# A change to a kernel

A Trainium2 kernel in raw Bass. Each change is traced through the code before it is run; then its result is given, and at the end why.

## The inputs

From the reference program:

~~~python
D_MODEL = 1024
BATCH = 1
SEQ = 512
DEPTH = 2
N_MEM = 256
RMS_EPS = 1e-6
N_SUBNORMS = 6
ML_HEADS = 4
ML_QK_DIM = D_MODEL // 2 // ML_HEADS
ML_V_DIM = D_MODEL // ML_HEADS
ML_CHUNK = 64
ML_GATE_CAP = 15.0
ML_IN_WIDTH = 2 * ML_HEADS * ML_QK_DIM + 2 * D_MODEL + 2 * ML_HEADS
SB_HEADS = 16
SB_HEAD_DIM = D_MODEL // SB_HEADS
SB_BLOCK = 128
XA_HEADS = 4
XA_HEAD_DIM = D_MODEL // XA_HEADS
D_FF = -(-8 * D_MODEL // (3 * 256)) * 256
N_ML_LAYERS = (DEPTH + 1) // 2
N_SB_LAYERS = DEPTH // 2
DEPTH_2 = 1
N_META = 16
HGRN_HEAD_V = 128
HGRN_WIDTH = D_MODEL // 2
HGRN_HEADS = HGRN_WIDTH // HGRN_HEAD_V
HGRN_EXPAND = 128
HGRN_KDIM = HGRN_HEADS * HGRN_EXPAND
CHUNK = 64
POOL_WINDOWS = (2, 4, 8, 16)
POOL_GROUPS = len(POOL_WINDOWS)
POOL_WIDTH = D_MODEL // 2
POOL_GROUP_DIM = POOL_WIDTH // POOL_GROUPS
D_FF_2 = 2816
CONV_WIDTH = 3
EPS = 1e-6
LOG_FLOOR = 1e-30
SPLITS = (HGRN_KDIM, HGRN_KDIM, HGRN_WIDTH, HGRN_WIDTH, POOL_WIDTH, D_MODEL, D_MODEL)
def setup_inputs(seed=0):
    out = dict(first_inputs(seed))
    for name, value in second_inputs(seed + 1).items():
        if name != "x":
            out[name + "_2"] = value
    return out
def setup_inputs(seed=0):
    import zlib
    import numpy as np
    out = dict(_drawn_inputs(seed))
    spreads = {}
    factors = {'ml_head_gain': 2.762,
     'meta_tokens_2': 2.862,
     'mix_norm_post_2': 3.044,
     'hgrn_out_norm_2': 5.481,
     'pool_scale_2': 4.024,
     'ffn_norm_post_2': 3.34,
     'ffn_conv_b_2': 8.0}
    for name, (base, spread) in spreads.items():
        noise = np.random.default_rng([zlib.crc32(name.encode()), seed]).standard_normal(out[name].shape)
        drawn = base * np.exp(spread * noise) if base else spread * noise
        out[name] = __import__('jax').numpy.asarray(drawn.astype(out[name].dtype))
    for name, factor in factors.items():
        out[name] = (out[name] * factor).astype(out[name].dtype)
    return out
~~~

## The kernel

This version passes the check below. Parts that the changes do not touch are left out, as marked.

~~~python
from contextlib import ExitStack
import numpy as np
import concourse.bass as bass
from concourse import mybir
from concourse.alu_op_type import AluOpType as ALU
F32 = mybir.dt.float32
F32R = mybir.dt.float32r
I32 = mybir.dt.int32
ACT = mybir.ActivationFunctionType
AX = mybir.AxisListType
P = 128
D = 1024
DT = D // P
S = 512
# ... lines 15 to 40 left out
HALF_VEC = {"hg_out": 0, "pool_scale": 1, "lower": 2}
# ... lines 42 to 59 left out
    def at(self, n):
        return self.sem, n
# ... lines 62 to 64 left out
        self.at = -(-nc.sbuf_base // 64) * 64
    def place(self, name, shape, dt=F32, over=None):
        size = 4 * int(np.prod(shape[1:]))
        at = self.at if over is None else over
# ... lines 69 to 122 left out
    at, before = 0, []
# ... lines 124 to 135 left out
def build(nc, units, xT, memT, vecs_d, gates_w, gates_b, pool_w, conv_d, consts_d, masks_d, out):
    assert units.shape[0] == UNITS
    ctx = ExitStack()
    with ctx:
# ... lines 140 to 173 left out
        ps = ctx.enter_context(nc.psum_tensor("ps", [P, 8, 512], F32))
# ... lines 175 to 256 left out
        low = vecs[:, len(VEC) * DT + 4 * HALF_VEC["lower"]:len(VEC) * DT + 4 * HALF_VEC["lower"] + 4]
# ... lines 258 to 266 left out
        act_own, dve_own, pool_own = sem("act_own"), sem("dve_own"), sem("pool_own")
# ... lines 268 to 277 left out
        sb_split, sb_c, sb_ab, sb_lo_at, sb_a0, sb_a = (
# ... lines 279 to 313 left out
        def tensor_engine():
# ... lines 315 to 549 left out
                    pe.wait_ge(*xa_p.at(4 * l + h + 1))
                    for n in range(2):
                        await_empty([4 + n])
                        for b in range(4):
                            ins = pe.transpose(ps[:, 4 + n, b * P:(b + 1) * P], Pn[:, 4 * (h % 2) + b, n * P:(n + 1) * P], ident)
                        ins.then_inc(*full[4 + n].up())
                        holds(("xa_pT", l, h, n), [4 + n], full[4 + n].now())
                def times_v(h):
                    for n in range(2):
                        pe.wait_ge(*emptied_at["xa_pT", l, h, n])
                    for n in range(2):
                        await_empty([6 + n])
                        for b in range(2):
                            ins = pe.matmul(ps[:, 6 + n, :], xa_v[:, b, h * XA_D + n * P:h * XA_D + (n + 1) * P], pT[:, 2 * (h % 2) + b, :],
                                            start=b == 0, stop=b == 1)
                        ins.then_inc(*full[6 + n].up())
                        holds(("xa_o", l, h, n), [6 + n], full[6 + n].now())
                scores(0)
                scores(1)
                turned(0)
                scores(2)
                turned(1)
                times_v(0)
                scores(3)
                turned(2)
                times_v(1)
                turned(3)
                times_v(2)
                times_v(3)
                arrive = {2 * h + n: emptied_at["xa_o", l, h, n] for h in range(XA_H) for n in range(2)}
                for o in range(DT - LAST[p + 1]):
                    output(f"xa_o{l}", o, SQUARE, u_rhs, ONE, four(o), arrive if o == 0 else None)
                last_outputs(p + 1, f"xa_o{l}", SQUARE, u_rhs, four, {6: 7, 7: 6})
            def ffn(i):
                n, p = (2, 5, 7)[i], (2, 5, 7)[i]
                if i < 2:
                    half_head(n, f"up{i}", wide, 3)
                    outputs(f"up{i}", PAIRS, u_rhs, ONE, wide, 3, 4)
                    norm_mean(n)
                    outputs(f"up{i}", PAIRS, u_rhs, ONE, wide, 4)
                else:
                    part_of = lambda o: ONE if o % 2 else GATE_PARTS
                    half_head(n, "up2", conv_banks, 3, part_of)
                    for o in range(3, 2 * FT):
                        output("up2", o, PAIRS, u_rhs, part_of(o), conv_banks(o))
                        if o == 3:
                            norm_mean(n)
                pe.wait_ge(*hid_lo_at.at(FT * i + FT - 2))
                arrive = {FT - 2: hid_lo_at.at(FT * i + FT - 1), FT - 1: hid_lo_at.at(FT * i + FT)}
                for o in range(DT - LAST[p]):
                    output(f"down{i}", o, DOWN, hid_rhs, WIDE, four(o), arrive if o == 0 else None)
                last_outputs(p, f"down{i}", DOWN, hid_cols, four, {7: 7})
                if i == 2:
                    half_mean(p, 1)
            def stick_breaking():
                half_head(3, "sb_q", wide, 3)
                outputs("sb_q", SQUARE, u_rhs, ONE, wide, 3, 4)
                norm_mean(3)
                outputs("sb_q", SQUARE, u_rhs, ONE, wide, 4)
                outputs("sb_k", SQUARE, u_rhs, ONE, lambda o: wide(o + 2))
                columns("sb", rstd[:, XS], 4, 0)
                def z(h, i):
                    R = slice(64 * h, 64 * h + 64)
                    products = ((sb_k_hi(i), sb_q_hi(i)), (sb_k_hi(i), sb_q_lo[:, i, :]), (sb_k_lo[:, i, :], sb_q_hi(i)))
                    if h == 0:
                        pe.wait_ge(*sb_split.at(4 + i + 1 if i < 4 else 2 * i + 2))
                    for n, blocks in enumerate(((3, 1, 2), (0,))):
                        if i:
                            pe.wait_ge(*(sb_a0, sb_a)[n].at(2 * (i - 1) + h + 1))
                        for b in blocks:
                            for at, (k_, q_) in enumerate(products):
                                pe.matmul(block(h, b), k_[R, b * P:(b + 1) * P], q_[R, b * P:S],
                                          start=b != 1 and at == 0, stop=False, skip_group_check=True)
                        for b in ((1, 2), (0,))[n]:
                            fill_ = sb_fill[:, 0:2 * P] if b == 1 else sb_fill[:, P:3 * P]
                            at = 3 * 512 * h + SB_PS[3 if b == 1 else b]
                            ins = pe.matmul(flat[:, at:at + 2 * P], ident_r, fill_, start=False, stop=False, skip_group_check=True)
                        ins.then_inc(*full[3 * h].up())
                        ready_at["sb_z", 2 * i + h, n] = full[3 * h].now()
                def sums(h, i):
                    at = 2 * i + h
                    pe.wait_ge(*sb_lo_at.at(2 * at + 1))
                    for b in (3, 2, 1, 0):
                        for j in range(3, b, -1):
                            for part in (sp_hi, sp_lo):
                                pe.matmul(block(h, b, (j - b) * P), neg_ones, part[:, h, SB_AT[j]:SB_AT[j] + S - j * P],
                                          start=False, stop=False, skip_group_check=True)
                        if b == 0:
                            pe.wait_ge(*sb_lo_at.at(2 * at + 2))
                        for part in (sp_hi, sp_lo):
                            ins = pe.matmul(block(h, b), neg_suffix, part[:, h, SB_AT[b]:SB_AT[b] + S - b * P],
                                            start=False, stop=part is sp_lo, skip_group_check=True)
                        if b < 2:
                            ins.then_inc(*full[3 * h + 1].up())
                            ready_at["sb_sums", at, 1 - b] = full[3 * h + 1].now()
                def mixed(o, k0, k1):
                    await_empty(four(o))
                    for k in range(k0, k1):
                        pe.wait_ge(*o_lo_at.at(8 + k + 1))
                        ins = tile(UNIT["sb_out"] + o, k, k, u_rhs, ONE, four(o), k == 0, k == UT - 1)
                    if k1 == UT:
                        ins.then_inc(*unit_done.up())
                        holds(("sb_out", o), four(o), unit_done.at(UNIT["sb_out"] + o + 1))
                def times_v(i):
                    pe.wait_ge(*sb_a.at(2 * i + 2))
                    if i >= 2:
                        pe.wait_ge(*o_lo_at.at(8 + i - 1))
                    for b in range(4):
                        for h in range(2):
                            ins = pe.matmul(ps[64 * h:64 * h + 64, 6 + i % 2, b * P:S], sb_v[:, b, i * P + 64 * h:i * P + 64 * h + 64],
                                            aT_of(h, i)[:, SB_AT[b]:SB_AT[b] + S - b * P], start=b == 0, stop=b == 3, skip_group_check=True)
                    ins.then_inc(*full[6 + i % 2].up())
                    ready_at["sb_av", i] = full[6 + i % 2].now()
                def first_scores():
                    await_empty([0, 1, 2])
                    pe.wait_ge(*sb_c.at(1))
                    z(0, 0)
                by_token("sb_v", u_tok, 4, [(3, first_scores)], lambda g, b: 4 - g + b)
                sums(0, 0)
                await_empty([3, 4, 5])
                z(1, 0)
                await_empty([6, 7])
                for i in range(SB_H // 2):
                    more = i + 1 < SB_H // 2
                    if i:
                        sums(0, i)
                    if more:
                        z(0, i + 1)
                    if i:
                        times_v(i - 1)
                    if not more:
                        pe.wait_ge(*sb_a.at(2 * i + 1))
                        mixed(0, 0, UT - 2)
                    sums(1, i)
                    if more:
                        z(1, i + 1)
                mixed(1, 0, UT - 2)
                mixed(2, 0, UT - 2)
                times_v(SB_H // 2 - 1)
                for k in (UT - 2, UT - 1):
                    for o in range(3):
                        mixed(o, k, k + 1)
                outputs("sb_out", SQUARE, u_rhs, ONE, four, 3)
            filled = [0]
            def fill(count):
                for at in range(filled[0], min(filled[0] + count, FILLERS * 6 * UT)):
                    o, half, k, n = at // (6 * UT), at // (3 * UT) % 2, at // 3 % UT, at % 3
                    u, bank, (c0, c1) = UNIT["mix_in"] + FIRST_FILLER + o, 6 + half, TWO[half]
                    if k == 0 and n == 0:
                        await_empty([bank])
                        if half == 0:
                            await_weights(u, 1)
                    w, r = ((w_hi[:, u % RING], u_hi), (w_hi[:, u % RING], u_lo), (w_lo[:, u % LAND], u_hi))[n]
                    ins = pe.matmul(ps[:, bank, 0:c1 - c0], w[:, k * P:(k + 1) * P], r[:, k, c0:c1],
                                    start=k == 0 and n == 0, stop=k == UT - 1 and n == 2)
                    if k == UT - 1 and n == 2:
                        if half == 0:
                            ins.then_inc(*full[bank].up())
                            holds(("fill", o, half), [bank], full[bank].now())
                        else:
                            ins.then_inc(*unit_done.up())
                            holds(("fill", o, half), [bank], unit_done.at(u + 1))
                    filled[0] = at + 1
            def hgrn(n_pass, nt, T, first):
                of_tile = lambda v, h, c: v[:, (h * nt + c) * T:(h * nt + c + 1) * T]
                levels = [B for B in LEVELS if B <= T]
# ... lines 716 to 812 left out
        def scalar_engine():
# ... lines 814 to 1019 left out
            def attend_memory(l):
# ... lines 1021 to 1041 left out
                def exponential(h):
                    j, B0 = h % 2, banks_at["xa_s", l, h][0]
                    act.wait_ge(*xa_max.at(4 * l + h + 1))
                    if h >= 2:
                        act.wait_ge(*ready_at["xa_pT", l, h - 2, 1])
                    for b in range(4):
                        ins = act.activation(Pn[:, 4 * j + b, :], ps[:, B0 + b // 2, (b % 2) * MEM:(b % 2 + 1) * MEM], ACT.Exp,
                                             bias=mx[:, 4 * j + b:4 * j + b + 1], scale=scale, accum_out=sm[:, 4 * j + b:4 * j + b + 1])
                    ins.then_inc(*emptied_by["xa_s", l, h])
# ... lines 1051 to 1059 left out
                exponential(0)
                exponential(1)
                weights_copy(0)
                exponential(2)
                weights_copy(1)
                out_hi(0)
                exponential(3)
                weights_copy(2)
                out_hi(1)
                weights_copy(3)
                out_hi(2)
                out_hi(3)
                out_and_norm(3 * l + 1, f"xa_o{l}", SQUARE, y_mix, ONE, f"up{l}")
            def ffn(i):
                n, p = (2, 5, 7)[i], (2, 5, 7)[i]
                norm_end(n, f"up{i}")
                if i == 2:
                    table("gelu_apprx_tanh_and_others")
                for o in range(2 * FT):
                    f_ = o // 2
                    hi_after(f"up{i}", PAIRS, o)
                    if o % 2 == 0 and i < 2:
                        act.wait_ge(*emptied_at[f"up{i}", o])
                        g_ = tmp[:, 2 * (f_ % 2), 0:S]
                        act.activation(g_, g_, ACT.Silu).then_inc(*silu_at.up())
                    elif o % 2 == 0:
                        act.wait_ge(*conv_at.at(f_ + 1))
                        c = sq[:, f_ % 2, 0:S]
                        act.activation(c, c, ACT.Gelu_apprx_tanh).then_inc(*silu_at.up())
                    else:
                        act.wait_ge(*hid_at.at(FT * i + f_ + 1))
                        act.activation(hid_hi[:, f_, :], tmp[:, 2 * (f_ % 2) + 1, 0:S], ACT.Copy).then_inc(*hid_hi_at.up())
                table("natural_log_exp_and_others")
                out_and_norm(p, f"down{i}", DOWN, y_ffn, ONE, ("sb_q", "mix_in", None)[i], mix_loads if i == 1 else None)
            def stick_breaking():
                norm_end(3, "sb_q")
                for name in ("sb_q", "sb_k"):
                    for o in range(DT):
                        hi_after(name, SQUARE, o)
                table("natural_log_exp_and_others")
                for n, (name, by) in enumerate((("ones", -1.0), ("neg_suffix", 1.0), ("ident", 1.0))):
                    act.activation(sums_c[:, n * P:(n + 1) * P], const(name), ACT.Copy, scale=by)
                for n in range(3):
                    ins = act.activation(sb_fill[:, n * P:(n + 1) * P], const("neg_suffix"), ACT.Copy, scale=1e30 if n < 2 else 0.0)
                ins.then_inc(*sb_c.up())
                own_at = {}
                def part(h, n):
                    return sp_[:, h, SB_PART[n][0]:SB_PART[n][1]]
                def absolute(h, i, n):
                    act.wait_ge(*ready_at["sb_z", 2 * i + h, n])
                    if n == 0 and i:
                        act.wait_ge(*ready_at["sb_sums", 2 * i + h - 2, 1])
                    act.activation(part(h, n), scores(h, n), ACT.Abs).then_inc(*act_own.up())
                    own_at["abs", h, n] = act_own.now()
                def exponential(h, i, n):
                    act.wait_ge(*own_at["abs", h, n])
                    act.activation(part(h, n), part(h, n), ACT.Exp, scale=-1.0).then_inc(*act_own.up())
                    own_at["exp", h, n] = act_own.now()
                def log1p(h, i, n):
                    act.wait_ge(*own_at["exp", h, n])
                    act.activation(part(h, n), part(h, n), ACT.Ln, bias=1.0).then_inc(*sb_ab.up())
                def weights(h, i, n):
                    at, (a, z_) = 2 * i + h, SB_PART[n]
                    old = i - 2 if h == 0 else i - 1
                    if n == 0 and old >= 0:
                        act.wait_ge(*ready_at["sb_av", old])
                    act.wait_ge(*ready_at["sb_sums", at, n])
                    act.activation(aT_of(h, i)[:, a:z_], scores(h, n), ACT.Exp).then_inc(*(sb_a0, sb_a)[n].up())
                def out_hi(i):
                    act.wait_ge(*ready_at["sb_av", i])
                    act.activation(u_hi[:, i, XS], ps[:, 6 + i % 2, :], ACT.Copy).then_inc(*o_hi_at.up())
                for j in range(8):
                    hi_to(UNIT["sb_v"] + j + LEAD + 1)
                    if j % 4 == 3:
                        if j == 3:
                            act.wait_ge(*emptied_at["sb", "columns"])
                        for b in (1, 3):
                            tokens("sb_v", b, j // 4, sb_v)
                    if j == 3:
                        for n in range(2):
                            absolute(0, 0, n)
                        for n in range(2):
                            exponential(0, 0, n)
                        for n in range(2):
                            log1p(0, 0, n)
                for i in range(SB_H // 2):
# ... lines 1146 to 1161 stand in the diff
                        for n in range(2):
                            exponential(0, i + 1, n)
                        for n in range(2):
                            log1p(0, i + 1, n)
                    weights(1, i, 0)
                    weights(1, i, 1)
                    if i:
                        out_hi(i - 1)
                out_hi(SB_H // 2 - 1)
                memory_load(1)
                y_out(3, "sb_out", SQUARE, y_mix, ONE, lambda o: memory_steps(1, o))
            evacuated = [0]
            def evacuate(n):
                for i in range(evacuated[0], n):
                    (c0, c1), name = TWO[i % 2], ("fill", i // 2, i % 2)
                    act.wait_ge(*ready_at[name])
                    act.activation(mix_dst(FIRST_FILLER + i // 2)[:, c0:c1], ps[:, 6 + i % 2, 0:HALF], ACT.Copy).then_inc(*emptied_by[name])
                    evacuated[0] = i + 1
            def hgrn(n_pass, nt, T, c0):
                W, w = nt * T, HG_H * nt * T
                by_head = lambda v: v[:, 0:w].rearrange("p (h t) -> p h t", h=HG_H)
                levels = [B for B in LEVELS if B <= T]
                before, tiles_before = (0, 4, 11)[n_pass], (0, 1, 3)[n_pass]
                b_ = f[:, :, c0:c0 + W]
                if n_pass:
                    act.wait_ge(*hg_end.at(tiles_before))
                else:
                    act.wait_ge(*emptied_at["mix_in", FIRST_FILLER - 1])
                evacuate((0, 2, 8)[n_pass])
                act.activation(by_head(o_hg), iT[:, :, c0:c0 + W], ACT.Copy).then_inc(*hg_i.up())
                for n, B in enumerate(levels):
                    e_, hb = ee[n % 2], B // 2
                    own = by_head(e_).rearrange("p h (n b) -> p h n b", b=B)
                    act.wait_ge(*hg_arg.at(before + n_pass + n + 1))
                    act.activation(own[:, :, :, 0:hb], own[:, :, :, 0:hb], ACT.Exp, scale=-1.0).then_inc(*hg_eA.up())
                    act.activation(own[:, :, :, hb:B], own[:, :, :, hb:B], ACT.Exp).then_inc(*hg_eB.up())
                    if n_pass and n in (0, 3):
                        evacuate((0, 3, 9)[n_pass] + n // 3)
                if n_pass:
                    evacuate((0, 5, 11)[n_pass])
                    hi_to(UNIT["mix_in"] + (0, 19, 22)[n_pass])
                last = b_.rearrange("p h (c t) -> p h c t", t=T)[:, :, :, T - 1:T]
                act.wait_ge(*hg_arg.at(before + n_pass + len(levels) + 1))
                act.activation(ee[0][:, 0:w], ee[0][:, 0:w], ACT.Exp).then_inc(*hg_eA.up())
                act.activation(decay_all[:, 0:HG_H * nt].rearrange("p (h c o) -> p h c o", h=HG_H, o=1), last, ACT.Exp)
                act.activation(by_head(ee[1]), b_, ACT.Exp).then_inc(*hg_eB.up())
                if n_pass:
                    evacuate((0, 6, 12)[n_pass])
                for c in range(nt):
                    t = tiles_before + c
                    for bank, dst, raised in ((2, i_tok, hg_it), (3, k_tok, hg_kt)):
                        act.wait_ge(*ready_at["hg_turned", t, bank])
                        if t:
                            act.wait_ge(*ready_at["hg_o", t - 1])
                        act.activation(dst[0:T, :], ps[0:T, bank, :], ACT.Copy).then_inc(*raised.up())
                if n_pass:
                    hi_to(UNIT["mix_in"] + (0, 20, 23)[n_pass])
                act.wait_ge(*ready_at["hg_o", tiles_before + nt - 1])
                flat_o = o_hg[:, 0:w]
                if nt > 1:
                    act.activation(flat_o.rearrange("p (c m) -> p c m", c=nt), ps[:, 4:4 + nt, 0:HG_H * T], ACT.Copy).then_inc(*hg_o.up())
                else:
                    act.activation(flat_o, ps[:, 4, 0:w], ACT.Copy).then_inc(*hg_o.up())
                act.wait_ge(*hg_o.now())
                act.activation(ee[0][:, 0:w], flat_o, ACT.Square).then_inc(*hg_osq.up())
                for c in range(nt):
                    s0, s1 = c * HG_H * T, (c + 1) * HG_H * T
                    act.wait_ge(*ready_at["hg_ss", n_pass, c])
                    act.activation(ee[1][:, s0:s1], ps[:, 2 + c, 0:s1 - s0], ACT.Ln, bias=eps[:, 0:1], scale=1.0 / P).then_inc(*act_own.up())
                act.wait_ge(*act_own.now())
                act.activation(ee[1][:, 0:w], ee[1][:, 0:w], ACT.Exp, scale=-0.5).then_inc(*hg_r.up())
                evacuate((2, 7, 13)[n_pass])
            def mix_loads():
                for dst, src in ((area(work, 896).bitcast(I32), masks_d), (area(late, N + 4 * META), consts_d[:, CONST["reset"][0]:CONST_ALL]),
                                 (area(late + N + 4 * META, 4 * P), pool_w)):
                    act.dma_start(dst, src).then_inc(*mix_loaded.up(16))
            def mix():
                act.wait_ge(*mix_gam.at(1))
                act.activation(gam, gam, ACT.Exp).then_inc(*mix_exp.up())
                norm_end(6, "mix_in")
# ... lines 1242 to 1293 left out
        def vector_engine():
            def own():
                dve.wait_ge(*dve_own.now())
# ... lines 1297 to 1302 left out
            def add(p, y, k, h=0):
# ... lines 1304 to 1312 left out
                own()
                dve.tensor_tensor(x[:, k, c0:c1], x[:, k, c0:c1], addend, ALU.add).then_inc(*x_new.up())
            def out_and_norm(p, name, y, a, w, following=True):
                first, n = DT - LAST[p], p + 1
                dve.memset(acc[:, :], 0.0).then_inc(*dve_own.up())
                def square(o, ready, c0, c1):
                    dve.wait_ge(*ready)
                    dve.tensor_tensor(sq[:, o % 2, c0:c1], y[:, o, c0 - a:c1 - a], y[:, o, c0 - a:c1 - a], ALU.mult).then_inc(*dve_own.up())
                    own()
# ... lines 1322 to 1366 left out
            def y_out(p, name, y, a, w, after=lambda o: None):
                dve.memset(acc[:, :], 0.0).then_inc(*dve_own.up())
                for o in range(DT):
                    dve.wait_ge(*emptied_at[name, o])
                    dve.tensor_tensor(sq[:, o % 2, 0:w], y[:, o, :], y[:, o, :], ALU.mult).then_inc(*dve_own.up())
                    own()
# ... lines 1373 to 1375 left out
            def mlstm():
# ... lines 1377 to 1392 left out
                for o in range(DT):
# ... lines 1394 to 1398 left out
                    if o == 1:
                        own()
# ... lines 1401 to 1416 left out
                for j in range(8):
# ... lines 1418 to 1421 left out
                    if j == 2:
# ... lines 1423 to 1425 left out
                        own()
# ... lines 1427 to 1468 left out
                def mean_square(h):
                    d = den[h % 2]
                    dve.wait_ge(*ready_at["ml_ss", h])
                    own()
# ... lines 1473 to 1509 left out
            def attend_memory(l):
# ... lines 1511 to 1539 left out
                def maximum(h):
# ... lines 1541 to 1546 left out
                    own()
                    dve.tensor_scalar(m_, m_, -scale, None, ALU.mult).then_inc(*xa_max.up())
                def normed(h):
# ... lines 1550 to 1553 left out
                    own()
# ... lines 1555 to 1569 left out
                normed(1)
                maximum(2)
                weights_copy(1)
                normed(2)
                out_lo(0)
                maximum(3)
                weights_copy(2)
                normed(3)
                out_lo(1)
                weights_copy(3)
                out_lo(2)
                out_lo(3)
                out_and_norm(3 * l + 1, f"xa_o{l}", y_mix, META, S)
            def ffn(i):
                n, p = (2, 5, 7)[i], (2, 5, 7)[i]
                dve.wait_ge(*rstd_at.at(n + 1))
                rs, name = rstd[:, XS], f"up{i}"
                for o in range(2 * FT):
                    f_ = o // 2
                    g_, w = tmp[:, 2 * (f_ % 2), 0:S], tmp[:, 2 * (f_ % 2) + 1, 0:S]
                    bank = ps[:, banks_at[name, o][0], :]
                    dve.wait_ge(*ready_at[name, o])
                    if o % 2 == 0 and f_ >= 2:
                        dve.wait_ge(*hid_lo_at.at(FT * i + f_ - 1))
                    if o % 2 == 0 and i < 2:
                        dve.tensor_tensor(g_, bank, rs, ALU.mult).then_inc(*emptied_by[name, o])
                    elif o % 2 == 0:
                        gt = tmp[:, 2 * (f_ % 2), 0:GW]
                        for (c0, c1), b in zip(GATE_PARTS, banks_at[name, o]):
                            ins = dve.tensor_tensor(gt[:, c0 - G0:c1 - G0], ps[:, b, 0:c1 - c0], rstd[:, c0:c1], ALU.mult)
                        ins.then_inc(*emptied_by[name, o])
                        dve.wait_ge(*emptied_at[name, o])
                        tap = lambda j: conv[:, f_, j:j + 1]
                        lag = lambda j: gt[:, META - G0 - j:META - G0 - j + S]
                        c = sq[:, f_ % 2, 0:S]
                        dve.tensor_scalar(c, lag(0), tap(2), tap(3), ALU.mult, ALU.add).then_inc(*dve_own.up())
                        own()
                        dve.scalar_tensor_tensor(c, lag(1), tap(1), c, ALU.mult, ALU.add).then_inc(*dve_own.up())
                        own()
                        dve.scalar_tensor_tensor(c, lag(2), tap(0), c, ALU.mult, ALU.add).then_inc(*conv_at.up())
                    else:
                        dve.tensor_tensor(w, bank, rs, ALU.mult).then_inc(*emptied_by[name, o])
                        dve.wait_ge(*emptied_at[name, o])
                        dve.wait_ge(*silu_at.at(FT * i + f_ + 1))
                        dve.tensor_tensor(w, w, g_ if i < 2 else sq[:, f_ % 2, 0:S], ALU.mult).then_inc(*hid_at.up())
                        dve.wait_ge(*hid_hi_at.at(FT * i + f_ + 1))
                        dve.tensor_tensor(hid_lo[:, f_, :], w, hid_hi[:, f_, :].bitcast(F32), ALU.subtract).then_inc(*hid_lo_at.up())
                out_and_norm(p, f"down{i}", y_ffn, META, S, i < 2)
            def stick_breaking():
                def split(v, hi, lo):
                    dve.tensor_copy(hi, v).then_inc(*dve_own.up())
                    own()
                    dve.tensor_tensor(lo, v, hi.bitcast(F32), ALU.subtract).then_inc(*sb_split.up())
                dve.wait_ge(*rstd_at.at(4))
                dve.wait_ge(*x_new.at(added(2, DT - 1, 1)))
                dve.wait_ge(*x_sum.at(summed(3, 7)))
                for o in range(DT):
                    scaled("sb_q", o, sb_qT[:, o, :], ONE, SB_D ** -0.5)
                    if o < 4:
                        dve.wait_ge(*emptied_at["sb_q", o])
                        split(sb_qT[:, o, :], sb_q_hi(o), sb_q_lo[:, o, :])
                for o in range(DT):
                    scaled("sb_k", o, sb_kT[:, o, :], ONE)
                    if o < 4:
                        dve.wait_ge(*emptied_at["sb_k", o])
                        split(sb_kT[:, o, :], sb_k_hi(o), sb_k_lo[:, o, :])
                rstd_columns("sb", 4)
                def softplus(h, i):
                    def chunk(n):
                        a, z_ = SB_PART[n]
                        return [t[:, h, a:z_] for t in (sp_, sp_hi, sp_lo)]
                    def value(n):
                        v = chunk(n)[0]
                        dve.wait_ge(*sb_ab.at(2 * (2 * i + h) + n + 1))
                        dve.scalar_tensor_tensor(v, scores(h, n), 0.0, v, ALU.max, ALU.add).then_inc(*dve_own.up())
                    def upper(n):
                        own()
                        dve.tensor_copy(chunk(n)[1], chunk(n)[0]).then_inc(*dve_own.up())
                    def lower(n):
                        v, hi, lo = chunk(n)
# ... lines 1650 to 1658 stand in the diff
                def out_lo(i):
                    dve.wait_ge(*o_hi_at.at(16 + i + 1))
                    dve.tensor_tensor(u_lo[:, i, XS], ps[:, 6 + i % 2, :], u_hi[:, i, XS].bitcast(F32), ALU.subtract).then_inc(*o_lo_at.up())
                for b in (0, 2):
                    tokens("sb_v", b, 0, sb_v)
                softplus(0, 0)
                for b in (0, 2):
                    tokens("sb_v", b, 1, sb_v)
                for i in range(SB_H // 2):
                    softplus(1, i)
                    if i + 1 < SB_H // 2:
                        softplus(0, i + 1)
                    if i:
                        out_lo(i - 1)
                    if i < 4:
                        if i == 0:
                            dve.wait_ge(*emptied_at["sb_q", DT - 1])
                            dve.wait_ge(*emptied_at["sb_k", DT - 1])
                        split(sb_qT[:, 4 + i, :], sb_q_hi(4 + i), sb_q_lo[:, 4 + i, :])
                        split(sb_kT[:, 4 + i, :], sb_k_hi(4 + i), sb_k_lo[:, 4 + i, :])
                out_lo(SB_H // 2 - 1)
                y_out(3, "sb_out", y_mix, META, S, lambda o: memory_steps(1, o))
            def hgrn(n_pass, nt, T, c0, first):
                W, w = nt * T, HG_H * nt * T
                by_head = lambda v: v[:, 0:w].rearrange("p (h t) -> p h t", h=HG_H)
                by_tile = lambda v: v[:, 0:w].rearrange("p (h c t) -> p h c t", h=HG_H, t=T)
                tile4 = lambda v: v.rearrange("p h (c t) -> p h c t", t=T)
                q_, k_, b_ = (v[:, :, c0:c0 + W] for v in (q_hg, kT_hg, f))
                sc3 = sc[0:T, 0:w].rearrange("p (g t) -> p g t", t=T)
                in_banks = lambda bank: ps[0:T, bank:bank + nt, 0:HG_H * T].rearrange("p c (h t) -> p (c h) t", t=T) if nt > 1 else                     ps[0:T, bank, 0:HG_H * T].rearrange("p (h t) -> p h t", t=T)
                bc = lambda v: v.rearrange("p (o t) -> p o t", o=1).broadcast_to([T, HG_H * nt, T])
                levels = [B for B in LEVELS if B <= T]
                before, tiles_before = (0, 4, 11)[n_pass], (0, 1, 3)[n_pass]
                if n_pass == 0:
                    own()
                else:
                    dve.wait_ge(*hg_end.now())
                dve.tensor_tensor(by_head(ac[1]), q_, k_, ALU.mult).then_inc(*hg_qk.up())
                diagonal = ps[0:T, 4, 0:2 * HG_H * nt].rearrange("p (g o) -> p g o", o=2)[:, :, 0:1].broadcast_to([T, HG_H * nt, T])
                def masked(n):
                    dve.wait_ge(*ready_at["hg_products", n_pass, n])
                    dve.wait_ge(*hg_sc.now())
                    dve.copy_predicated(sc3, bc(masks[0:T, n, 0:T]), in_banks(2 * (n % 2))).then_inc(*hg_sc.up())
                def level_args(n):
                    B, e_ = levels[n], ee[n % 2]
                    hb = B // 2
                    blk = lambda v: v.rearrange("p h (n b) -> p h n b", b=B)
                    if n >= 2:
                        dve.wait_ge(*hg_k.at(before + n - 1))
                        dve.wait_ge(*hg_q.at(before + n - 1))
                    dve.tensor_tensor(blk(by_head(e_)), blk(b_), blk(b_)[:, :, :, hb - 1:hb].broadcast_to([P, HG_H, W // B, B]),
                                      ALU.subtract).then_inc(*hg_arg.up())
                level_args(0)
                for n, B in enumerate(levels):
                    hb = B // 2
                    if n + 1 < len(levels):
                        level_args(n + 1)
                    blk = lambda v: v.rearrange("p h (n b) -> p h n b", b=B)
                    own_ = lambda v: blk(by_head(v))
                    e_, a_ = ee[n % 2], ac[n % 2]
                    dve.wait_ge(*hg_eB.at(before + n_pass + n + 1))
                    if n >= 2:
                        dve.wait_ge(*ready_at["hg_products", n_pass, n - 2])
                    dve.tensor_tensor(own_(a_)[:, :, :, hb:B], blk(q_)[:, :, :, hb:B], own_(e_)[:, :, :, hb:B], ALU.mult).then_inc(*hg_q.up())
                    if n:
                        masked(n - 1)
                    else:
                        dve.wait_ge(*ready_at["hg_diag", n_pass])
                        dve.tensor_tensor(sc3, diagonal, bc(ident[0:T, 0:T]), ALU.mult).then_inc(*hg_sc.up())
                n = len(levels) - 1
                last = tile4(b_)[:, :, :, T - 1:T]
                dve.wait_ge(*ready_at["hg_products", n_pass, n])
                dve.wait_ge(*hg_q.now())
                dve.tensor_tensor(by_tile(ee[0]), last.broadcast_to([P, HG_H, nt, T]), tile4(b_), ALU.subtract).then_inc(*hg_arg.up())
                masked(n)
                dve.wait_ge(*hg_eA.at(before + n_pass + len(levels) + 1))
                dve.tensor_tensor(by_head(ac[0]), k_, by_head(ee[0]), ALU.mult).then_inc(*hg_ke.up())
                dve.wait_ge(*hg_eB.at(before + n_pass + len(levels) + 1))
                dve.tensor_tensor(by_head(ac[1]), q_, by_head(ee[1]), ALU.mult).then_inc(*hg_ke.up())
                for c in range(nt):
# ... lines 1739 to 1754 left out
            def mix():
# ... lines 1756 to 1758 left out
                own()
                dve.tensor_tensor(gam, gam, lb, ALU.mult).then_inc(*dve_own.up())
                own()
                dve.tensor_tensor(lb, gam, gam, ALU.subtract).then_inc(*dve_own.up())
                own()
                dve.tensor_scalar(lb, lb, 0.0, 1.0, ALU.max, ALU.min).then_inc(*dve_own.up())
                own()
                dve.tensor_scalar(lb1, lb, -1.0, 1.0, ALU.mult, ALU.add).then_inc(*dve_own.up())
                own()
                dve.wait_ge(*rstd_at.at(7))
                def pool_sums(gi, width):
                    src, d, n = vp[:, gi, :], 1, 0
                    dve.wait_ge(*mix_scaled.at(2))
                    while d < width:
                        dst = sq[:, n % 2, :]
                        own()
# ... lines 1775 to 1777 left out
                def pool_means(gi, width):
                    src = sq[:, gi_buf(gi), :]
                    own()
                    dve.tensor_tensor(src[:, 0:META], src[:, 0:META], inv[:, gi, :], ALU.mult)
                    dve.tensor_scalar(src[:, META:N], src[:, META:N], 1.0 / width, None, ALU.mult).then_inc(*dve_own.up())
                    own()
# ... lines 1784 to 1789 left out
                for o in range(FIRST_FILLER):
# ... lines 1791 to 1801 left out
                    if o == 7:
                        own()
# ... lines 1804 to 1812 left out
                    if o in (10, 11):
                        own()
# ... lines 1815 to 2021 left out
~~~

## The check

Each version is built for the chip and then run in the instruction-level simulator with its race detector on. The run must end, and the outputs must be finite and agree with the reference within bounds. A version can fail by a data race, a semaphore race, a deadlock, NaN or inf, wrong values, a read of memory that it has not written, or a refusal by the build. The simulator fills memory that was never written with NaN and refuses most reads of bytes that still belong to an earlier tile. The race detector takes semaphore waits and drains, with what follows from them, as order. Queue order serves between TensorE's matmuls and transposes, except in the row-tile case below; on another engine it does not order a compute instruction's write after an earlier compute instruction's read, whatever the distance. It also counts as data races, when nothing orders them, two engines on one PSUM bank and 32-partition quadrant, reads included; two matmuls from different row tiles of one tiling mode into one bank and quadrant; and two Pool instructions in which different Q7 cores both read or both write the same 16 partitions, the cores being counted from each operand's start partition. A wait on an engine's compute instruction covers its earlier compute instructions. Most reads of SBUF or PSUM bytes last written under another tensor's name are refused, padding included.

## Change 1, to the kernel above

~~~diff
--- before.py
+++ after.py
@@ -1146,16 +1146,19 @@
                     if i == 0:
                         for n in range(2):
                             weights(0, i, n)
-                    for n in range(2):
-                        absolute(1, i, n)
-                    if i:
+                        for n in range(2):
+                            absolute(1, i, n)
+                            exponential(1, i, n)
+                            log1p(1, i, n)
+                    else:
+                        for n in range(2):
+                            absolute(1, i, n)
                         weights(0, i, 0)
-                    exponential(1, i, 0)
-                    if i:
+                        exponential(1, i, 0)
                         weights(0, i, 1)
-                    exponential(1, i, 1)
-                    for n in range(2):
-                        log1p(1, i, n)
+                        exponential(1, i, 1)
+                        for n in range(2):
+                            log1p(1, i, n)
                     if i + 1 < SB_H // 2:
                         for n in range(2):
                             absolute(0, i + 1, n)
@@ -1650,9 +1653,14 @@
                         dve.tensor_tensor(lo, v, hi.bitcast(F32), ALU.subtract).then_inc(*sb_lo_at.up())
                     value(0)
                     upper(0)
-                    value(1)
-                    own()
-                    lower(0)
+                    if i or not h:
+                        value(1)
+                        own()
+                        lower(0)
+                    else:
+                        own()
+                        lower(0)
+                        value(1)
                     upper(1)
                     own()
                     lower(1)
~~~

### Trace

1. The diff, hunk by hunk.
 - Scalar engine, stick-breaking loop. For i == 0 the order was abs(1,0,0), abs(1,0,1), exp 0, exp 1, log1p 0, log1p 1. It becomes abs, exp, log1p for n=0, then the same for n=1. For i > 0 the same calls appear in the old order under `else`. It touches `sp_[:, 1, ...]`, the PSUM scores of h=1 (banks 3 to 5), `act_own` and `sb_ab`.
 - Vector engine, `softplus`. For h == 1 and i == 0 the order becomes own, lower(0), value(1). Every other (h, i) keeps value(1), own, lower(0). It touches `sp_`, `sp_hi`, `sp_lo`, the PSUM scores, `dve_own` and `sb_lo_at`.

2. Scalar hunk, i > 0. The old sequence was abs 0, abs 1, weights(0,i,0), exp(1,i,0), weights(0,i,1), exp(1,i,1), log1p 0, log1p 1. The new `else` branch spells out exactly that. At i=1, a middle i=4 and the last i=7 the instruction stream is identical.

3. Scalar hunk, i = 0, counts. `log1p` raises `sb_ab`. h=0, i=0 gave 1 and 2; h=1, i=0 gives 3 at n=0 and 4 at n=1, in the same order as before. `value(n)` waits `sb_ab.at(2 * (2 * i + h) + n + 1)`, which is 3 and 4. The counts agree. `exponential` waits `own_at["abs", h, n]` and `log1p` waits `own_at["exp", h, n]`, each recorded at its own increment, so each step inside a chunk stays ordered after the one it reads.

4. Scalar hunk, i = 0, liveness. abs(1,0,1) waits `ready_at["sb_z", 1, 1]`, raised by `z(1, 0)`. TensorE issues `z(1, 0)` after `sums(0, 0)` and `await_empty([3, 4, 5])`. It has `if i:` around its wait on `sb_a0`/`sb_a`, so nothing in it needs log1p(1,0,0). No cycle arises.

5. Does the interleaving put ScalarE and VectorE on one bank? Once log1p(1,0,0) raises `sb_ab` to 3, `value(0)` may read scores(1,0) while abs(1,0,1) reads scores(1,1). From `z`, group n=0 holds blocks (3, 1, 2) and group n=1 holds block 0. Block 0 is `q_[R, 0:S]` wide, 512 fp32 columns. The Trainium skill's PSUM page limits one matmul output to one bank of 512 fp32, so block 0 fills a whole bank alone. Blocks 3, 1 and 2 are therefore in the other two banks of h=1. This pair does not collide.

6. Vector hunk, (h, i) = (1, 0), operands. `upper(0)` writes `sp_hi` and raises `dve_own`; the new `own()` waits for it, and it covers value(0) too. `lower(0)` then reads `sp_` and `sp_hi` of chunk 0, both complete. `value(1)` works in place on chunk 1 of `sp_` after `sb_ab` reaches 4. `upper(1)` opens with its own `own()`, which covers value(1). SBUF ordering within the engine holds.

7. Vector hunk, `sb_lo_at` counts. softplus(0,0) raises 1 and 2; softplus(1,0) raises 3 at lower(0) and 4 at lower(1). `sums(1, 0)` has at = 1 and waits `sb_lo_at.at(2 * at + 1)` = 3 and later `sb_lo_at.at(2 * at + 2)` = 4. The numbers still match, but what the value 3 implies has changed. Before, value(1) preceded lower(0) on VectorE, so 3 also meant that scores(1,1) had been read. Now 3 only covers value(0), upper(0) and lower(0).

8. Does TensorE touch block 0 of h=1 between the waits for 3 and 4? Running `sums(1, 0)`:
 - wait 3.
 - b=3: no j; the neg_suffix pair goes into block 3.
 - b=2: j=3 with neg_ones, then neg_suffix into block 2.
 - b=1: j=3, 2, then neg_suffix, then the increment of `full[4]`.
 - b=0: `for j in range(3, b, -1)` gives j=3, 2, 1. Each j issues `pe.matmul(block(h, b, (j - b) * P), neg_ones, part[...], start=False, ...)` into block(1,0). Only after these six matmuls does `if b == 0: pe.wait_ge(*sb_lo_at.at(2 * at + 2))` run.
 So six accumulating matmuls write block 0's bank with only 3 known. Their moving operands are chunk-0 slices for blocks 3, 2 and 1, so the data they read is ready.

9. What else could order `value(1)` of (1,0) before those writes? `value(1)` is `dve.scalar_tensor_tensor(v, scores(h, n), 0.0, v, ALU.max, ALU.add)`, a PSUM read of block 0 of h=1. It waits for `sb_ab` 4, that is log1p(1,0,1). TensorE's instructions before `sums(1, 0)` in trip i=0 are `z(0, 1)`, waiting `sb_a0.at(1)` and `sb_a.at(1)`. Those are raised by weights(0,0,0) and weights(0,0,1), issued on ScalarE before any h=1 work. They imply nothing about value(1), nor about abs(1,0,1). The `times_v` call is skipped at i=0, and `mixed` needs the last trip. No wait covers the read.

10. The ScalarE read abs(1,0,1) has the same gap. It now sits after log1p(1,0,0). VectorE reaches lower(0) from `sb_ab` 3 alone, so `sb_lo_at` 3 can arrive while abs(1,0,1) is unissued or in progress. In the old order abs(1,0,1) preceded log1p(1,0,0), and value(1) also required log1p(1,0,1) before lower(0).

11. Consequence. TensorE writes bank × quadrants of block(1,0) while VectorE, and ScalarE as well, read them with no order. The PSUM page calls simultaneous access by two engines to one bank and quadrant a collision, and the bytes themselves overlap. Where the writes land first, softplus also takes z plus partial negative sums instead of z, giving wrong attention weights for head 1. That is a value effect of the same unordered pair.

12. Other (h, i). For h=0, and for h=1 with i ≥ 1, `if i or not h` keeps value(1) before lower(0), so `sb_lo_at` 2·at+1 still covers the block 0 reads. The fault is confined to at = 1. Lines defining `scores` and `SB_PS` are left out, but `z` pairs n=1 with block 0 and `ready_at["sb_z", ..., 1]`, which is sufficient.

13. Weighing. Counts, liveness and operand legality hold; no semaphore value becomes ambiguous. The moved `lower(0)` releases TensorE's cross-block sums into block 0 of head 1 before `value(1)` and without cover for abs(1,0,1). The missing order exists on every schedule, so the race detector should report it, ahead of any value comparison. The forecast is a data race on PSUM between the `sums(1, 0)` matmuls for b=0 and those reads.

Verdict before the run: it fails with a data race (chance of passing: 3 in 100).

### Result

The version failed with a data race.

~~~text
PsumBankConflict: PSUM bank conflict (core 0): PE WRITE(ps) and the earlier DVE READ(ps) both use PSUM bank 5, partitions 0-31, and nothing orders them: the earlier instruction is DVE instruction #501 and engine PE is only synchronized with DVE instructions through #500.
Prior Instruction I-18070 : DVE TensorScalarPtr wait:S[sb_log1p]>=4 out=[dt.float32@arena_68_set+18432:[[24640, 128], [1, 512]]] in=[dt.float32@ps_set+2560:[[4096, 128], [1, 512]], 0, dt.float32@arena_68_set+18432:[[24640, 128], [1, 512]]] op0=AluOpType.max reverse0=False op1=AluOpType.add reverse1=False apply_transpose=False is_tensor_scalar_addr=False is_scalar_tensor_tensor=True is_tensor_tensor_scan=False negate_second_output=False  update:S[dve_own]++1
Current Instruction I-4847 :  PE Matmult out=[dt.float32@ps_set+2944:[[4096, 128], [1, 128]]] in=[dt.float32r@sp_hi_75_set+1280:[[2560, 128], [1, 128]], dt.float32r@sums_c_86_set:[[512, 128], [1, 128]]] start_tensor_calc=False stop_tensor_calc=False tile_size=(128, 128) tile_position=(0, 0) 
~~~

## Trying a fix

Steps 7 to 10 found this. DVE instruction #501, waiting `sb_log1p` >= 4, is `value(1)`; PE is covered only through #500. PE's output at 2944 is `block(1, 0, 3 * P)`, bank 5. The count 4 must precede block 0's first matmul; waiting in `sums` keeps the early `lower(0)`.

~~~diff
--- before.py
+++ after.py
@@ -631,4 +631,6 @@
                     pe.wait_ge(*sb_lo_at.at(2 * at + 1))
                     for b in (3, 2, 1, 0):
+                        if b == 0 and at == 1:
+                            pe.wait_ge(*sb_lo_at.at(2 * at + 2))
                         for j in range(3, b, -1):
                             for part in (sp_hi, sp_lo):
~~~

For at = 1 the count 4 comes from `lower(1)`, which follows `value(1)`, and that follows log1p(1,0,1) and abs(1,0,1). Both reads of bank 5 therefore precede the six matmuls. Neither engine needs those matmuls to reach count 4, so no deadlock appears, and the later equal wait is harmless. Blocks 3, 2 and 1 still start at count 3. The remaining risk is a second fault tied to the left-out bank tables. Chance of passing: 94 in 100.

The patched version passed the check.

The check found no race and no deadlock, and the values agreed; the patched version was not run on a chip. The wait cures the fault and keeps both hunks. It gives up the overlap of block 0's six cross-block matmuls with `upper(1)` and `lower(1)`, which they do not need. A TensorE wait on the `dve_own` increment of `value(1)` would be narrower, but was not run. The ScalarE hunk was never tested alone.

## Why change 1 failed

The deciding rule, two engines on one PSUM bank and quadrant with nothing ordering them, is in the message and the Trainium skill's PSUM page. The kernel before the change ran `value(1)` and `own()` before `lower(0)`, so 3 covered the read. A chip can be harmed: an overlap raises `PSUM_COLLISION`, and early sums would corrupt the z that is read. Whether they overlap in time was not measured.

The trace in hindsight. Step 8 decided it, with the changed meaning of 3 from step 7. Step 9 excluded other cover; the `sb_split` wait in `z(0, 1)`, which it does not list, is for 6 and is met by splits made before `softplus`. Step 5 placed block 0 alone in a bank, and step 12 tied `scores(1, 1)` to it, without the left-out `SB_PS` and `scores`; the message settles both, with a 512-column read at bank 5. The second exposed read, `absolute(1, 0, 1)` in step 10, is real by the code but not named in the message; the patched version does not leave it exposed, since `sb_lo_at` 4 follows `sb_ab` 4.

To carry over. When a signalling instruction is moved ahead of another access on its engine, list every consumer of that semaphore value and check whether any access it releases conflicts with the overtaken one, in PSUM by bank and quadrant, with nothing else to order the two. Here these were accumulating matmuls placed before the next wait.
